# A change to a kernel

A Trainium2 kernel in raw Bass for eight cores. Each change is traced through the code before it is run; then its result is given, and at the end why.

## The reference

~~~python
import jax, jax.numpy as jnp
from jax import lax
import numpy as np
D_MODEL = 1024
BATCH = 8
SEQ = 2048
DEPTH = 1
MLA_HEADS = 8
MLA_NOPE = 64
MLA_ROPE = 32
MLA_V = 64
Q_LORA = 384
KV_LORA = 256
ROPE_THETA = 10000.0
SWA_HEADS = 8
SWA_KV_HEADS = 2
SWA_HEAD_DIM = 64
WINDOW = 128
Q_BLOCK = 128
D_FF = 4 * D_MODEL
EPS = 1e-6
MIX_WIDTH = MLA_HEADS * MLA_V + SWA_HEADS * SWA_HEAD_DIM
SWA_Q_COLS = SWA_HEADS * SWA_HEAD_DIM
SWA_KV_COLS = SWA_KV_HEADS * SWA_HEAD_DIM
IN_COLS = Q_LORA + KV_LORA + MLA_ROPE + SWA_Q_COLS + 2 * SWA_KV_COLS
N_MOD = 6
kernel_name = "hybrid_mla_swa_sink_alibi_sqrelu_adaln"
def rmsnorm(x, g):
    xf = x.astype(jnp.float32)
    y = xf * lax.rsqrt(jnp.mean(xf * xf, axis=-1, keepdims=True) + EPS)
    return (y * g.astype(jnp.float32)).astype(x.dtype)
def rope(x, pos):
    r = x.shape[-1]
    freqs = ROPE_THETA ** (-jnp.arange(0, r, 2, dtype=jnp.float32) / r)
    ang = pos[:, None] * freqs[None, :]
    cos = jnp.cos(ang)[None, :, None, :]
    sin = jnp.sin(ang)[None, :, None, :]
    xf = x.astype(jnp.float32)
    x1, x2 = xf[..., : r // 2], xf[..., r // 2:]
    out = jnp.concatenate([x1 * cos - x2 * sin, x1 * sin + x2 * cos], axis=-1)
    return out.astype(x.dtype)
def alibi_slopes(n):
    return jnp.asarray([2.0 ** (-8.0 * (h + 1) / n) for h in range(n)], dtype=jnp.float32)
def mla_group(q_lat, kv_lat, k_rope, g_qa, w_qb, g_kva, w_kvb):
    b, s, _ = q_lat.shape
    q = jnp.einsum('bsr,rhd->bshd', rmsnorm(q_lat, g_qa), w_qb)
    kv = jnp.einsum('bsr,rhd->bshd', rmsnorm(kv_lat, g_kva), w_kvb)
    pos = jnp.arange(s, dtype=jnp.float32)
    q_nope = q[..., :MLA_NOPE]
    q_pe = rope(q[..., MLA_NOPE:], pos)
    k_nope = kv[..., :MLA_NOPE]
    v = kv[..., MLA_NOPE:]
    k_pe = rope(k_rope[:, :, None, :], pos)[:, :, 0, :]
    scale = (MLA_NOPE + MLA_ROPE) ** -0.5
    nb = s // Q_BLOCK
    qn_b = q_nope.reshape(b, nb, Q_BLOCK, MLA_HEADS, MLA_NOPE).transpose(1, 0, 2, 3, 4)
    qp_b = q_pe.reshape(b, nb, Q_BLOCK, MLA_HEADS, MLA_ROPE).transpose(1, 0, 2, 3, 4)
    kpos = jnp.arange(s)
    def block(args):
        i, qn, qp = args
        sc = (jnp.einsum('bqhd,bkhd->bhqk', qn, k_nope).astype(jnp.float32)
              + jnp.einsum('bqhd,bkd->bhqk', qp, k_pe).astype(jnp.float32)) * scale
        qpos = i * Q_BLOCK + jnp.arange(Q_BLOCK)
        causal = kpos[None, :] <= qpos[:, None]
        sc = jnp.where(causal[None, None], sc, -jnp.inf)
        p = jax.nn.softmax(sc, axis=-1).astype(v.dtype)
        return jnp.einsum('bhqk,bkhd->bqhd', p, v)
    out = lax.map(block, (jnp.arange(nb), qn_b, qp_b))
    return out.transpose(1, 0, 2, 3, 4).reshape(b, s, MLA_HEADS * MLA_V)
def swa_group(q, k, v, sinks):
    b, s, _ = q.shape
    nb = s // Q_BLOCK
    grp = SWA_HEADS // SWA_KV_HEADS
    qb = q.reshape(b, nb, Q_BLOCK, SWA_KV_HEADS, grp, SWA_HEAD_DIM)
    kb = k.reshape(b, nb, Q_BLOCK, SWA_KV_HEADS, SWA_HEAD_DIM)
    vb = v.reshape(b, nb, Q_BLOCK, SWA_KV_HEADS, SWA_HEAD_DIM)
    zpad = jnp.zeros_like(kb[:, :1])
    kw = jnp.concatenate([jnp.concatenate([zpad, kb[:, :-1]], axis=1), kb], axis=2)
    vw = jnp.concatenate([jnp.concatenate([zpad, vb[:, :-1]], axis=1), vb], axis=2)
    sc = jnp.einsum('bnqkgd,bnjkd->bnkgqj', qb, kw).astype(jnp.float32) * (SWA_HEAD_DIM ** -0.5)
    qi = jnp.arange(Q_BLOCK)[:, None] + Q_BLOCK
    kj = jnp.arange(2 * Q_BLOCK)[None, :]
    dist = qi - kj
    blk = jnp.arange(nb)
    valid = ((dist >= 0) & (dist < WINDOW))[None] & ((blk[:, None, None] > 0) | (kj[None] >= Q_BLOCK))
    slopes = alibi_slopes(SWA_HEADS).reshape(SWA_KV_HEADS, grp)
    sc = sc - slopes[:, :, None, None] * dist.astype(jnp.float32)[None, None]
    sc = jnp.where(valid[None, :, None, None], sc, -jnp.inf)
    sink = jnp.broadcast_to(sinks.astype(jnp.float32).reshape(1, 1, SWA_KV_HEADS, grp, 1, 1),
                            sc.shape[:-1] + (1,))
    p = jax.nn.softmax(jnp.concatenate([sc, sink], axis=-1), axis=-1)[..., :-1]
    out = jnp.einsum('bnkgqj,bnjkd->bnqkgd', p.astype(v.dtype), vw)
    return out.reshape(b, s, SWA_Q_COLS)
def setup_inputs(seed: int = 0) -> dict:
    key = jax.random.key(seed)
    ks = jax.random.split(key, 20)
    n = jax.random.normal
    f32 = jnp.float32
    return {
        "x": n(ks[0], (BATCH, SEQ, D_MODEL), f32),
        "c": n(ks[1], (BATCH, D_MODEL), f32),
        "w_ada": n(ks[2], (DEPTH, D_MODEL, N_MOD * D_MODEL), f32) * D_MODEL ** -0.5,
        "b_ada": n(ks[3], (DEPTH, N_MOD * D_MODEL), f32) * 0.02,
        "norm_mix_g": 1.0 + 0.05 * n(ks[4], (DEPTH, D_MODEL), f32),
        "w_in": n(ks[5], (DEPTH, D_MODEL, IN_COLS), f32) * D_MODEL ** -0.5,
        "g_qa": 1.0 + 0.05 * n(ks[6], (DEPTH, Q_LORA), f32),
        "w_qb": n(ks[7], (DEPTH, Q_LORA, MLA_HEADS, MLA_NOPE + MLA_ROPE), f32) * Q_LORA ** -0.5,
        "g_kva": 1.0 + 0.05 * n(ks[8], (DEPTH, KV_LORA), f32),
        "w_kvb": n(ks[9], (DEPTH, KV_LORA, MLA_HEADS, MLA_NOPE + MLA_V), f32) * KV_LORA ** -0.5,
        "sinks": 0.5 * n(ks[10], (DEPTH, SWA_HEADS), f32),
        "w_o": n(ks[11], (DEPTH, MIX_WIDTH, D_MODEL), f32) * MIX_WIDTH ** -0.5,
        "norm_mlp_g": 1.0 + 0.05 * n(ks[12], (DEPTH, D_MODEL), f32),
        "w_up": n(ks[13], (DEPTH, D_MODEL, D_FF), f32) * D_MODEL ** -0.5,
        "w_down": n(ks[14], (DEPTH, D_FF, D_MODEL), f32) * D_FF ** -0.5,
        "final_g": 1.0 + 0.05 * n(ks[15], (D_MODEL,), f32),
    }
def reference(x, c, w_ada, b_ada, norm_mix_g, w_in, g_qa, w_qb, g_kva, w_kvb, sinks,
              w_o, norm_mlp_g, w_up, w_down, final_g):
    o1 = Q_LORA
    o2 = o1 + KV_LORA
    o3 = o2 + MLA_ROPE
    o4 = o3 + SWA_Q_COLS
    o5 = o4 + SWA_KV_COLS
    silu_c = jax.nn.silu(c)
    for l in range(DEPTH):
        mod = jnp.einsum('bd,de->be', silu_c, w_ada[l]) + b_ada[l]
        sh1, sc1, g1, sh2, sc2, g2 = jnp.split(mod[:, None, :], N_MOD, axis=-1)
        h = rmsnorm(x, norm_mix_g[l]) * (1.0 + sc1) + sh1
        proj = jnp.einsum('bsd,de->bse', h, w_in[l])
        y_mla = mla_group(proj[..., :o1], proj[..., o1:o2], proj[..., o2:o3],
                          g_qa[l], w_qb[l], g_kva[l], w_kvb[l])
        y_swa = swa_group(proj[..., o3:o4], proj[..., o4:o5], proj[..., o5:], sinks[l])
        mix = jnp.concatenate([y_mla, y_swa], axis=-1)
        x = x + g1 * jnp.einsum('bse,ed->bsd', mix, w_o[l])
        h = rmsnorm(x, norm_mlp_g[l]) * (1.0 + sc2) + sh2
        u = jnp.square(jax.nn.relu(jnp.einsum('bsd,df->bsf', h, w_up[l])))
        x = x + g2 * jnp.einsum('bsf,fd->bsd', u, w_down[l])
    return rmsnorm(x, final_g)
~~~

## The kernel

This version passes the check below. Parts that the changes do not touch are left out, as marked.

~~~python
import numpy as np
import concourse.bass as bass
import concourse.mybir as mybir
from concourse.bass_utils import run_bass_kernel_spmd
from contextlib import ExitStack
F32 = mybir.dt.float32
BF16 = mybir.dt.bfloat16
ALU = mybir.AluOpType
AF = mybir.ActivationFunctionType
T = 2048
D = 1024
NT = 16
KC = 8
NG = 4
EPS = 1e-6
NEG = -1.0e6
PH_ALL = "sa012x3yce"
def _sz(dt):
    return 2 if dt == BF16 else 4
class Alloc:
    def __init__(self, name, lo, hi, phases):
        self.name, self.lo, self.hi, self.phases = name, lo, hi, phases
        self.bufs = []
        self.overl = []
class Buf:
    __slots__ = ("name", "alloc", "w", "r", "dsem", "dcnt")
    def __init__(self, name, alloc=None):
        self.name, self.alloc = name, alloc
        self.w = None
        self.r = []
        self.dsem = None
        self.dcnt = 0
        if alloc is not None:
            alloc.bufs.append(self)
class Op:
    __slots__ = ("eng", "fn", "deps", "sig", "cnt", "dma", "dbuf", "dval")
    def __init__(self, eng, fn):
        self.eng, self.fn = eng, fn
        self.deps = []
        self.sig = False
        self.cnt = 0
        self.dma = False
        self.dbuf = None
        self.dval = 0
class Sched:
    ENGS = ["pe", "act", "dve", "pool", "sp"]
    def __init__(self):
        self.ops = {e: [] for e in self.ENGS}
        self.final = []
    def _add_dep(self, op, d, kind):
        if d is None or d is op:
            return
        if (not d.dma) and d.eng == op.eng:
            if op.eng == "pe" or op.eng == "sp":
                return
        op.deps.append((d, d.dbuf.dcnt if d.dma else 0))
# ... lines 57 to 74 left out
    def op(self, eng, fn, r=(), w=()):
        o = Op(eng, fn)
        self._collect(o, r, w)
        self.ops[eng].append(o)
        return o
    def dma(self, q, fn, key, r=(), w=()):
        o = Op(q, fn)
        o.dma = True
        o.dbuf = key
        self._collect(o, r, w)
        key.dcnt += 16
        o.dval = key.dcnt
        self.ops[q].append(o)
        return o
    def emit(self, nc, es, block, handles):
        sem_budget = [0]
        def newsem(name):
            sem_budget[0] += 1
            return es.enter_context(nc.semaphore(name))
        esem = {e: newsem("s_" + e) for e in ["pe", "act", "dve", "pool"]}
# ... lines 95 to 145 left out
        def _(h):
            run("pe", h)
        @block.scalar
        def _(h):
            run("act", h)
        @block.vector
        def _(h):
            run("dve", h)
        @block.gpsimd
        def _(h):
            run("pool", h)
        @block.sync
        def _(h):
            run("sp", h)
class Arena:
    def __init__(self, nbytes, plan):
        self.nbytes, self.plan = nbytes, plan
        self.allocs = []
        self.t = None
    def alloc(self, name, nbytes, phases):
        nbytes = (nbytes + 63) // 64 * 64
        lo = self.plan[name] if self.plan is not None else 0
        a = Alloc(name, lo, lo + nbytes, phases)
        if self.plan is not None:
            for o in self.allocs:
                if o.lo < a.hi and a.lo < o.hi:
                    assert not set(o.phases) & set(a.phases), (o.name, a.name)
                    o.overl.append(a)
                    a.overl.append(o)
        self.allocs.append(a)
        return a
# ... lines 177 to 223 left out
SBUF_BYTES = 207 * 1024
def build_program(plan=None):
    nc = bass.Bass("TRN2", target_bir_lowering=False)
    S = Sched()
    AR = Arena(SBUF_BYTES, plan)
    def din(name, shape, dt=F32):
        return nc.dram_tensor(name, list(shape), dt, kind="ExternalInput").ap()
# ... lines 231 to 244 left out
    out_d = nc.dram_tensor("out", [NG * 128, KC * 512], F32, kind="ExternalOutput").ap()
    es = ExitStack()
    with es:
        AR.t = es.enter_context(nc.sbuf_tensor("arena", [128, AR.nbytes // 2], BF16))
        PS = es.enter_context(nc.psum_tensor("ps", [128, 8, 512], F32))
        bankb = [Buf(f"bank{i}") for i in range(8)]
        def bk(i, rows=None, cols=None):
            r0, r1 = rows if rows else (0, 128)
            c0, c1 = cols if cols else (0, 512)
            return PS[r0:r1, i, c0:c1]
        def region(name, shape, dtype, phases):
            free = 1
            for s in shape[1:]:
                free *= s
            a = AR.alloc(name, free * _sz(dtype), phases)
            return a, AR.ap(a, shape, dtype)
        def tile1(name, shape, dtype, phases):
            a, v = region(name, shape, dtype, phases)
            return v, Buf(name, a)
        IDENTB, bIDENT = tile1("identb", [128, 128], BF16, PH_ALL)
        ONESB, bONES = tile1("onesb", [128, 128], BF16, PH_ALL)
        EPSC, bEPS = tile1("epsc", [128, 1], F32, PH_ALL)
        a_MOD, MODCOL = region("modcol", [128, 48], F32, PH_ALL)
        bMOD = [Buf(f"mod{j}", a_MOD) for j in range(24)]
        COLS, bCOLS = tile1("cols", [128, 96], F32, PH_ALL)
        CCOL, BADA, GQKV, SINK = COLS[:, 0:8], COLS[:, 8:56], COLS[:, 80:85], COLS[:, 88:96]
        GCOLS = COLS[:, 56:80].rearrange("p (a b) -> p a b", a=3, b=8)
# ... lines 272 to 280 left out
        WUP, bWUP, WDN, bWDN = [], [], [], []
        def mlp_weights(pu, pd):
            i = len(WUP)
            v, b = tile1(f"WUP{i}", [128, 8, 1024], BF16, pu)
            WUP.append(v)
            bWUP.append(b)
            v, b = tile1(f"WDN{i}", [128, 8, 1024], BF16, pd)
            WDN.append(v)
            bWDN.append(b)
# ... lines 290 to 294 left out
        SQ2, bSQ2 = [], []
        NSQ2 = 11
# ... lines 297 to 301 left out
        RX2, bRX2 = tile1("RX2", [128, 512], F32, "ce")
# ... lines 303 to 312 left out
        X1T, bX1, bX1D = [], [], []
# ... lines 314 to 320 left out
        UT, bUT = [], []
# ... lines 322 to 359 left out
        NQ = 10
# ... lines 361 to 382 left out
        NSQ = 6
# ... lines 384 to 399 left out
        TK = [LATF[:, i, :] for i in range(2)]
# ... lines 401 to 421 left out
        PSTR = AR.nbytes // 2
        arena_handle = AR.t
        def rap(off, dims, parts=128):
            return bass.AP(tensor=arena_handle, offset=off, ap=[[PSTR, parts]] + [list(d) for d in dims])
        def v_tile_out(t):
            return rap(V_E0[t // 4] + (t % 4) * 768, [[192, 4], [128, 2], [1, 64]])
        def vaug(t, h):
            return rap(V_E0[t // 4] + (t % 4) * 768 + (h // 2) * 192 + (0 if h % 2 == 0 else 64), [[1, 128]])
        def swv_tile_out(t):
            return rap(SWV_E0 + t * 192, [[128, 2], [1, 64]])
        def swvaug(t, kv):
            return rap(SWV_E0 + t * 192 + (0 if kv == 0 else 64), [[1, 128]])
        def bcast_row(d_ap, n):
            return bass.AP(tensor=d_ap.tensor, offset=d_ap.offset, ap=[[0, 128], [1, n]])
        def mm(bank, rows, cols, lhsT, rhs, start, stop, r):
            S.op("pe", lambda h: h.matmul(bk(bank, rows, cols), lhsT=lhsT, rhs=rhs, start=start, stop=stop),
                 r=r, w=[bankb[bank]])
        def rstd_rows(bank, dst, bdst, nf):
            S.op("act", lambda h: h.activation(out=dst, in_=bk(bank), func=AF.Ln, scale=1.0 / nf, bias=EPSC),
                 r=[bankb[bank], bEPS], w=[bdst])
            S.op("act", lambda h: h.activation(out=dst, in_=dst, func=AF.Exp, scale=-0.5), r=[bdst], w=[bdst])
        def copy_on(eng, out, in_, r, w):
            if eng == "act":
                S.op("act", lambda h: h.activation(out=out, in_=in_, func=AF.Copy), r=r, w=w)
            else:
                S.op(eng, lambda h: h.tensor_copy(out=out, in_=in_), r=r, w=w)
        def ada_dma(n2, slot):
            S.dma("pool", lambda h: h.dma_start(out=WAD[slot].rearrange("p a b -> p (a b)"),
                                                in_=wada_d[n2 * 128:(n2 + 1) * 128, :]), bWAD[slot], w=[bWAD[slot]])
        def ada_items(n2, slot, bank, nxt=None):
            items = []
            for half in range(2):
                def go(half=half):
                    for k in range(8):
                        mm(bank, None, (half, half + 1), WAD[slot][:, k, half * 128:(half + 1) * 128], SILU[:, k:k + 1],
                           k == 0, k == 7, [bSILU, bWAD[slot]])
                    if half == 1:
                        S.op("dve", lambda h: h.tensor_tensor(out=MODCOL[:, 2 * n2:2 * n2 + 2], in0=bk(bank, None, (0, 2)),
                                                              in1=BADA[:, 2 * n2:2 * n2 + 2], op=ALU.add),
                             r=[bankb[bank], bCOLS], w=[bMOD[n2]])
                        if nxt is not None:
                            ada_dma(nxt, slot)
# ... lines 464 to 466 left out
        def x_dma(G, after=()):
            for i in range(2):
                S.dma("sp", lambda h, i=i: h.dma_start(
                    out=XT[:, 4 * i:4 * i + 4, :].rearrange("p a b -> p (a b)"),
                    in_=xt_d[G * 128:(G + 1) * 128, i * 2048:(i + 1) * 2048]), bXD[i], r=list(after),
                      w=[bXD[i]] + bXT[4 * i:4 * i + 4])
        bankr = [Buf(f"bankr{i}") for i in range(8)]
        def x_square(k):
            S.op("act", lambda h: h.activation(out=SQX[k], in_=XT[:, k, :], func=AF.Square),
                 r=[bXD[k // 4], bXT[k]], w=[bSQX[k]])
        def x_sum(k, bank):
            mm(bank, None, None, ONESB, SQX[k], k == 0, k == 7, [bONES, bSQX[k]])
            if k == 7:
                rstd_rows(bank, RX, bRX, D)
        def x_scale(k, i=1):
            S.op("dve", lambda h: h.scalar_tensor_tensor(out=HTG[i][:, k, :], in0=XT[:, k, :], scalar=GC1[:, k:k + 1],
                                                         in1=RX, op0=ALU.mult, op1=ALU.mult),
                 r=[bXD[k // 4], bXT[k], bRX, bGC1], w=[bHTG[i][k]])
        class Rot:
            def __init__(self, banks):
                self.banks, self.i = banks, 0
            def next(self):
                b = self.banks[self.i % len(self.banks)]
                self.i += 1
                return b
# ... lines 492 to 497 left out
                def go(i=i, l=l, rr_=rr_, bufs=bufs):
                    if i == 0:
                        st["b"] = rot.next()
                    mm(st["b"], rows, cols, l, rr_, i == 0, i == n - 1, bufs)
                    if i == n - 1:
                        if hold[0] is None:
                            after(st["b"])
                        else:
                            hold[0].append(lambda: after(st["b"]))
                items.append(go)
            return items
        def proj(rot, blk, after, G):
            HT, bHT = HTG[min(G, 1)], bHTG[min(G, 1)]
            return group(rot, None, None, [(WIN[blk][:, k, :], HT[:, k, :], [bWIN[blk], bHT[k]]) for k in range(8)], after)
        def it(fs, cost=1.0, tag=None):
            return [(cost, f, tag if i == len(fs) - 1 else None) for i, f in enumerate(fs)]
        def swa_streams(G, rot):
            def plus(eng, out, in_, m, r, w):
                if eng == "act":
                    S.op("act", lambda h: h.activation(out=out, in_=in_, func=AF.Identity, bias=BCOL[:, m:m + 1]), r=r + [bBCOL], w=w)
                else:
                    S.op("dve", lambda h: h.tensor_scalar(out=out, in0=in_, scalar1=BCOL[:, m:m + 1], scalar2=None, op0=ALU.add),
                         r=r + [bBCOL], w=w)
            def swk_after(b):
                plus("act" if G == 0 else "dve", SWK[:, G * 512:(G + 1) * 512], bk(b), 5, [bankb[b]], [bSWK[G]])
            def swq_after(c4):
                def f(b):
                    plus("act" if c4 % 2 == 0 or G == 0 else "dve", SWQ[:, :, c4, :],
                         bk(b).rearrange("p (a b) -> p a b", a=4, b=128), 6 + c4, [bankb[b]], [bSWQ[c4]])
                return f
            def swv_after(t):
                def f(b):
                    S.op("dve", lambda h: h.tensor_tensor(
                        out=swv_tile_out(t), in0=bk(b, None, (0, 128)).rearrange("p (a b) -> p a b", a=2, b=64),
                        in1=BIASV.rearrange("p (a b) -> p a b", a=2, b=64), op=ALU.add), r=[bankb[b], bBIASV], w=[bSWV[t]])
                return f
# ... lines 534 to 543 left out
        def ada_stream(n2, rot):
            nxt = n2 + 2 if n2 + 2 < 24 else None
            st = {}
            def half(i):
                if i == 0:
                    st["it"] = ada_items(n2, n2 % 2, rot.next(), nxt)
                st["it"][i]()
            return [(2.5, lambda: half(0), None), (2.5, lambda: half(1), None)]
        def pool_sum(acc, bacc, sqs, bsqs, i, n):
            if i == 0:
                return
            first = (sqs[0], [bsqs[0]]) if i == 1 else (acc, [bacc])
            out = (sqs[1], [bsqs[1]]) if i == n - 1 else (acc, [bacc])
            S.op("pool", lambda h: h.tensor_tensor(out=out[0], in0=first[0], in1=sqs[1], op=ALU.add),
                 r=first[1] + [bsqs[1]], w=out[1])
        square_items = [(2.0, lambda k=k: x_square(k), None) for k in range(8)]
        def x_sum_stream(rot):
            st = {}
            def go(k):
                if k == 0:
                    st["b"] = rot.next()
                x_sum(k, st["b"])
            return it([lambda k=k: go(k) for k in range(8)])
        def csx_load(G):
            S.dma("sp", lambda h: h.dma_start(out=CSX, in_=csx_d[:, G * 512:(G + 1) * 512]), bCSX, w=[bCSX])
# ... lines 569 to 572 left out
                def f(b):
                    s = sq_ctr[0] % NSQ
                    sq_ctr[0] += 1
                    lat[m] = s
                    if m < 2 and G > 0:
                        S.op("dve", lambda h: h.tensor_scalar(out=LATF[:, m, :], in0=bk(b), scalar1=BCOL[:, m:m + 1], scalar2=None,
                                                              op0=ALU.add), r=[bankb[b], bBCOL], w=[bLF[m]])
                        S.op("pool", lambda h: h.tensor_tensor(out=SQ[s], in0=LATF[:, m, :], in1=LATF[:, m, :], op=ALU.mult),
                             r=[bLF[m]], w=[bSQ[s]])
                        return
                    if m < 2:
                        S.op("act", lambda h: h.activation(out=LATF[:, m, :], in_=bk(b), func=AF.Identity, bias=BCOL[:, m:m + 1]),
                             r=[bankb[b], bBCOL], w=[bLF[m]])
                    else:
                        S.op("dve", lambda h: h.tensor_scalar(out=QRAW[:, m - 2, :], in0=bk(b), scalar1=GQKV[:, m - 2:m - 1],
                                                              scalar2=BCOL[:, 10 + m:11 + m], op0=ALU.mult, op1=ALU.add),
                             r=[bankb[b], bCOLS, bBCOL], w=[bQR[m - 2], bankr[b]])
                    def square():
                        S.op("act", lambda h: h.activation(out=SQ[s], in_=bk(b), func=AF.Square, bias=BCOL[:, m:m + 1]),
                             r=[bankb[b], bBCOL] + ([bankr[b]] if m >= 2 else []), w=[bSQ[s]])
                    if G == 0 and m >= 2:
                        squares_later.append(square)
                    else:
                        square()
# ... lines 597 to 601 left out
                    def go(j=j, m=m):
                        if j == 0:
                            st["b"] = rot.next()
                        mm(st["b"], None, None, ONESB, SQ[lat[m]], j == 0, j == len(ms) - 1, [bONES, bSQ[lat[m]]])
                        if j == len(ms) - 1:
                            rstd_rows(st["b"], RR[i], bRR[i], nf)
                            then()
                    out.append(go)
                return out
            def kv_norm():
                for m in range(2):
                    S.op("dve", lambda h, m=m: h.scalar_tensor_tensor(out=KVN[:, m, :], in0=LATF[:, m, :], scalar=GQKV[:, 3 + m:4 + m],
                                                                      in1=RR[0], op0=ALU.mult, op1=ALU.mult),
                         r=[bLF[m], bRR[0], bCOLS], w=[bKN[m]])
            def q_norm():
                S.op("dve", lambda h: h.tensor_tensor(out=CSX, in0=CSX, in1=RR[1], op=ALU.mult),
                     r=[bCSX, bRR[1]], w=[bCSX])
            def rope_after(b):
                for i in range(2):
                    r0 = 64 + 32 * i
                    S.op("dve", lambda h, i=i, r0=r0: h.scalar_tensor_tensor(
                        out=TK[i][64:96, :], in0=bk(b, (r0, r0 + 32)), scalar=BCOL[r0:r0 + 32, 10:11], in1=CSX[r0:r0 + 32, :],
                        op0=ALU.add, op1=ALU.mult), r=[bankb[b], bCSX, bBCOL], w=[bTK[i]])
            def rope_add():
                for i in range(2):
                    r0 = 64 + 32 * i
                    S.op("dve", lambda h, r0=r0: h.tensor_tensor(out=KPE[r0:r0 + 32, :], in0=TK[0][64:96, :],
                                                                in1=TK[1][64:96, :], op=ALU.add),
                         r=bTK, w=[bKPE])
            def rope_copy(h0):
                for hh in range(h0, h0 + 4):
                    S.op("dve", lambda h, hh=hh: h.tensor_copy(out=K_[G][64:128, hh, :], in_=KPE[64:128, :]),
                         r=[bKPE], w=[bK[G][hh][1]])
            def k_after(hp):
                def f(b):
                    for half in range(2):
                        hh = 2 * hp + half
                        copy_on("dve" if half and G > 0 else "act", K_[G][0:64, hh, :], bk(b, (half * 64, half * 64 + 64)),
                                [bankb[b]], [bK[G][hh][0]])
                return f
            def v_after(t):
                def f(b):
                    copy_on("dve", v_tile_out(t), bk(b).rearrange("p (a b c) -> p a b c", a=4, b=2, c=64),
                            [bankb[b]], [bV[G][t % 4]])
                return f
            def q_after(hh):
                qs = (G * 8 + hh) % NQ
                def f(b):
                    S.op("dve", lambda h: h.tensor_tensor(out=QG[qs], in0=bk(b), in1=CSX, op=ALU.mult),
                         r=[bankb[b], bCSX], w=[bQG[qs]])
                return f
            def v_ones():
                S.op("pool", lambda h: h.memset(rap(V_E0[G] + 64, [[192, 16], [1, 64]]), 1.0), w=[bVones[G]])
# ... lines 655 to 668 left out
        def run_items(items):
            for _, f, _ in items:
                f()
# ... lines 672 to 685 left out
        def win_dma(blk):
            S.dma("pool", lambda h: h.dma_start(out=WIN[blk].rearrange("p a b -> p (a b)"),
                                                in_=win_d[blk * 128:(blk + 1) * 128, :]), bWIN[blk], w=[bWIN[blk]])
# ... lines 689 to 769 left out
        def bias_v(bank):
            for k in range(8):
                for i in range(2):
                    mm(bank, None, (0, 128), SHB[:, i, k, :], WIN[10][:, k, :], k == 0 and i == 0, k == 7 and i == 1,
                       [bSHB, bWIN[10]])
            S.op("dve", lambda h: h.tensor_copy(out=BIASV, in_=bk(bank, None, (0, 128))), r=[bankb[bank]], w=[bBIASV])
        ada_dma(8, 0)
        ada_dma(9, 1)
        MLA_SCALE = float(96 ** -0.5)
        SWA_SCALE = 0.125
        SPAIRS = [(0, 1), (2, 3)]
        OBANKS = [4, 5]
        LAG = 2
# ... lines 783 to 814 left out
        def emit_scores(u):
            u.pair = SPAIRS[ctr["sp"] % 2]
            ctr["sp"] += 1
            if u.kind == "mla":
# ... lines 819 to 828 left out
                for (idx, c0, c1) in u.msk:
                    b = u.pair[idx]
                    S.op("pe", lambda h, b=b, c0=c0, c1=c1: h.matmul(bk(b, None, (c0, c1)), lhsT=IDENTB, rhs=TRI[:, 0:c1 - c0],
                                                                     start=False, stop=True, skip_group_check=True),
                         r=[bIDENT, bTRI], w=[bankb[b]])
            else:
                n, kv = u.n, u.kv
                r0, r1 = kv * 64, kv * 64 + 64
                qv = SWQ[r0:r1, n % 4, :, :].rearrange("p a b -> p (a b)")
                for idx in ((0, 1) if n > 0 else (1,)):
                    tkt = n - 1 + idx
                    b = u.pair[idx]
                    mm(b, None, None, SWK[r0:r1, tkt * 128:(tkt + 1) * 128], qv, True, False, [bSWK[tkt // 4]] + bSWQ)
                    mm(b, None, None, IDENTB, SMASK[:, idx, kv, :], False, True, [bIDENT, bSM])
        def emit_exp(u):
            u.pt = p = ctr["pt"] % 3
            ctr["pt"] += 1
            if u.kind == "mla":
                i0, i1, c0, c1 = u.exp
                sc = MLA_SCALE
            else:
                i0, i1, c0, c1 = (0 if u.n > 0 else 1), 2, 0, 512
                sc = SWA_SCALE
            b0 = u.pair[0]
            if i1 - i0 == 2:
                S.op("act", lambda h: h.activation(out=PT[p][:, :, c0:c1], in_=PS[:, b0:b0 + 2, c0:c1], func=AF.Exp, scale=sc),
                     r=[bankb[b0], bankb[b0 + 1]], w=[bPT[p]])
            else:
                S.op("act", lambda h: h.activation(out=PT[p][:, i0, c0:c1], in_=bk(b0 + i0, None, (c0, c1)), func=AF.Exp, scale=sc),
                     r=[bankb[b0 + i0]], w=[bPT[p]])
        def norm_pair(nl, out_ap, in_num, in_ld, w):
            S.op("act", lambda h: h.activation(out=LD[nl], in_=LD[nl], func=AF.Exp, scale=-1.0), r=bLD[nl], w=bLD[nl])
            S.op("pool", lambda h: h.tensor_tensor(out=out_ap, in0=in_num, in1=in_ld, op=ALU.mult),
                 r=bNUM[nl] + bLD[nl], w=w)
        def emit_pv(u):
            p, ob = u.pt, u.ob
            if u.kind == "mla":
                for i, (j, idx, c0, c1, q0) in enumerate(u.pv):
                    S.op("pe", lambda h, j=j, idx=idx, c0=c0, c1=c1, q0=q0, st=u.first and i == 0,
                         sp_=u.last and i == len(u.pv) - 1: h.matmul(
                             bk(ob, None, (q0, q0 + c1 - c0)), lhsT=vaug(j, u.h), rhs=PT[p][:, idx, c0:c1], start=st, stop=sp_,
                             skip_group_check=True),
                         r=[bV[j // 4][j % 4], bVones[j // 4], bPT[p]], w=[bankb[ob]])
                if not u.last:
                    return
                odd = u.h % 2
# ... lines 875 to 878 left out
                u_dn = (0, 64) if odd else (64, 128)
                S.op("dve", lambda h: h.tensor_copy(out=NUM[nl][u_lo[0]:u_lo[1], :], in_=bk(ob, u_lo)),
                     r=[bankb[ob]], w=[bNUM[nl][odd]])
                def later():
                    S.op("act", lambda h: h.activation(out=LD[nl][u_lo[0]:u_lo[1], :], in_=bk(ob, u_dn), func=AF.Ln),
                         r=[bankb[ob]], w=[bLD[nl][odd]])
                    if odd:
                        hp = u.h // 2
                        norm_pair(nl, MIXT[u.G][:, hp, :], NUM[nl], LD[nl], [bMIXT[u.G][hp]])
                deferred.append(later)
            else:
                n, kv = u.n, u.kv
                idxs = (0, 1) if n > 0 else (1,)
                for ii, idx in enumerate(idxs):
                    tkt = n - 1 + idx
                    mm(ob, None, None, swvaug(tkt, kv), PT[p][:, idx, :], ii == 0, ii == len(idxs) - 1,
                       [bSWV[tkt], bSWVones, bPT[p]])
                if kv == 0:
# ... lines 897 to 899 left out
                dn = (0, 64) if kv else (64, 128)
                S.op("dve", lambda h: h.tensor_tensor(out=LD[nl][o[0]:o[1], :], in0=bk(ob, dn), in1=ESK[o[0]:o[1], :], op=ALU.add),
                     r=[bankb[ob], bESK], w=[bLD[nl][kv]])
                S.op("dve", lambda h: h.tensor_copy(out=NUM[nl][o[0]:o[1], :], in_=bk(ob, o)),
                     r=[bankb[ob]], w=[bNUM[nl][kv]])
                def later():
                    S.op("act", lambda h: h.activation(out=LD[nl], in_=LD[nl], func=AF.Ln), r=bLD[nl], w=bLD[nl])
                    q4 = lambda v: v.rearrange("p (g q) -> p g q", g=4, q=128)
                    norm_pair(nl, MIXT[u.G][:, 4:8, (n % 4) * 128:(n % 4 + 1) * 128], q4(NUM[nl]), q4(LD[nl]),
                              [bMIXT[u.G][4][n % 4]])
                if kv:
                    deferred.append(later)
        def load_up(q):
            s_ = q % 2
            for i in range(2):
                S.dma("pool", lambda h, i=i: h.dma_start(
                    out=WUP[s_][:, 4 * i:4 * i + 4, :].rearrange("p a b -> p (a b)"),
                    in_=wup_d[q * 128:(q + 1) * 128, i * 4096:(i + 1) * 4096]), bWUP[s_], w=[bWUP[s_]] if i == 0 else [])
        def load_down(q):
            s_ = q % 2
            for i in range(2):
                S.dma("pool", lambda h, i=i: h.dma_start(
                    out=WDN[s_][:, 4 * i:4 * i + 4, :].rearrange("p a b -> p (a b)"),
                    in_=wdn_d[q * 128:(q + 1) * 128, i * 4096:(i + 1) * 4096]), bWDN[s_], w=[bWDN[s_]] if i == 0 else [])
        def load_pass(q):
            load_up(q)
            load_down(q)
# ... lines 927 to 929 left out
        def run_deferred():
            while deferred:
                deferred.pop(0)()
        done = set()
        budget = [0.0]
        def pop():
            c, f, tag = filler.pop(0)
            f()
            if tag:
                done.add(tag)
            return c
        def fill(c):
            budget[0] += c
            while filler and budget[0] >= filler[0][0]:
                budget[0] -= pop()
        def need(tag):
            while tag not in done:
                pop()
                budget[0] = 0.0
        def push_unit(u, c):
            emit_scores(u)
            emit_exp(u)
            run_deferred()
            fill(c / 2)
            pending.append(u)
            if len(pending) > LAG:
                emit_pv(pending.pop(0))
            fill(c / 2)
# ... lines 958 to 960 left out
        def x1_dma(G):
            S.dma("sp", lambda h: h.dma_start(out=X1T[G].rearrange("p a b -> p (a b)"), in_=xt_d[G * 128:(G + 1) * 128, :]),
                  bX1D[G], w=[bX1D[G]] + bX1[G])
        def flat(ls):
            return [x for l in ls for x in l]
        def spread(pe, side):
            out, n, m, d = [], len(pe), len(side), 0
            for i, x in enumerate(pe):
                out.append(x)
                while d < m and (d + 1) * n <= (i + 1) * m:
                    out.append(side[d])
                    d += 1
            return out + side[d:]
        scale_items = [(3.5, lambda k=k: x_scale(k), None) for k in range(8)]
        done |= {("qp", 0, 0), ("qp", 0, 1)} | {("qp", g, h_) for g in range(1, NG) for h_ in range(8)}
        sq2 = {}
        sq2_ctr = [0]
        def square_of(G, k, eng="act", tree=False):
            s = sq2_ctr[0] % NSQ2
            sq2_ctr[0] += 1
            sq2[(G, k)] = s
            if eng == "act":
                S.op("act", lambda h: h.activation(out=SQ2[s], in_=X1T[G][:, k, :], func=AF.Square), r=[bX1[G][k]], w=[bSQ2[s]])
            else:
                S.op("pool", lambda h: h.tensor_tensor(out=SQ2[s], in0=X1T[G][:, k, :], in1=X1T[G][:, k, :], op=ALU.mult),
                     r=[bX1[G][k]], w=[bSQ2[s]])
            if tree:
                s0 = sq2[(G, max(k - 1, 0))]
                pool_sum(ACC2, bACC2, [SQ2[s0], SQ2[s]], [bSQ2[s0], bSQ2[s]], k, 8)
        def wo_items(G, rot, eng):
            mix = [([bMIXT[G][c]] if c < 4 else bMIXT[G][4]) for c in range(8)]
            items = []
            for fb in range(8):
                def after(b, fb=fb):
                    S.op("dve", lambda h: h.scalar_tensor_tensor(
                        out=X1T[G][:, fb, :], in0=bk(b), scalar=MODCOL[:, 16 + fb:17 + fb], in1=X1T[G][:, fb, :],
                        op0=ALU.mult, op1=ALU.add), r=[bankb[b], bMOD[8 + fb // 2], bX1D[G], bX1[G][fb]], w=[bX1[G][fb]])
                    square_of(G, fb, eng, tree=True)
                items += it(group(rot, None, None, [(WO[:, c, fb * 128:(fb + 1) * 128], MIXT[G][:, c, :], mix[c] + [bWO])
                                                    for c in range(8)], after))
            return items
        def c_wo(G, between=()):
            for i, (_, f, _) in enumerate(wo_items(G, rotC, "act")):
                if i % 8 == 0 and 3 <= i // 8 < 3 + len(between):
                    between[i // 8 - 3]()
                f()
        def adas(a, b):
            return [ada_stream(n2, rotB) for n2 in range(a, b)]
        for G in range(NG):
            swap = [(0.0, lambda G=G: csx_load(G + 1), None)]
            xnext = [(0.0, lambda G=G: x_dma(G + 2), None)] if G + 2 < NG else []
            scales = [[x] for x in scale_items]
            if G == 0:
                bq = [(5.0, lambda: bias_cols([6, 7, 8, 9], rotB.next()), None)]
                bv = [(5.0, lambda: bias_v(rotB.next()), None)]
                sq = [[x] for x in square_items]
                groups = [qp[2], qp[3]] + spread([bq, swq_[0]], sq[:4]) + spread([swq_[1], swq_[2]], sq[4:])
                groups += [x_sum_stream(rotB)] + spread([swq_[3], bv] + swv_ + qp[4:], scales) + [swap, xnext]
            else:
                k_, q_, v_ = swa_streams(G, rotB)
                groups = [swap] + [k_] + q_ + v_
                if G + 1 < NG:
                    groups += spread([[]] * 3, scales) + [xnext]
            if G + 1 < NG:
                lats, kvstat, kr, rope, qstat, kp, vp, qp = a_streams(G + 1, rotB)
                body = lats + [kvstat, kr, qstat] + rope
# ... lines 1027 to 1035 left out
            else:
                filler += flat(groups[1:])
                S.dma("pool", lambda h: h.dma_start(out=WO.rearrange("p a b -> p (a b)"), in_=wo_d), bWO, w=[bWO])
                x1_dma(0)
                filler.append((0.0, lambda: x1_dma(1), None))
                filler += wo_items(0, rotB, "pool")
            order = []
            for hp in range(4):
                for hh in (2 * hp, 2 * hp + 1):
                    order += mla_units(G, hh)
                ns = [hp] if 0 < G < NG - 1 else [[], [0], [1], [2, 3]][hp]
                for n_ in ns:
                    for kv in range(2):
# ... lines 1049 to 1052 left out
                        order.append(u)
            left = len(order)
            for u in order:
                need(("swa", u.n) if u.kind == "swa" else ("qp", G, u.h))
# ... lines 1057 to 1060 left out
        while pending:
            emit_pv(pending.pop(0))
            run_deferred()
        S.op("dve", lambda h: h.scalar_tensor_tensor(out=GC2, in0=MODCOL[:, 32:40], scalar=1.0, in1=GCOLS[:, 1, :],
                                                     op0=ALU.add, op1=ALU.mult), r=bMOD[16:20] + [bCOLS], w=[bGC2])
        for g in range(2, NG):
            x1_dma(g)
        load_pass(0)
        rotC = Rot([0, 1, 2, 3])
        rotS = Rot([4, 5])
        def sums(G, tree=False):
            b = rotS.next()
            for k in ((7,) if tree else range(8)):
                s = sq2[(G, k)]
                mm(b, None, None, ONESB, SQ2[s], tree or k == 0, k == 7, [bONES, bSQ2[s]])
            rstd_rows(b, RX2, bRX2, D)
        tmp_ctr = [0]
        def in_parts(first, one, n):
            def turn(i):
                if i == 0:
                    first()
                else:
                    for k in range((i - 1) * 8 // n, i * 8 // n):
                        one(k)
            return [lambda i=i: turn(i) for i in range(n + 1)]
        def c_norm(G):
            def one(k):
                t_ = tmp_ctr[0] % 3
                tmp_ctr[0] += 1
                S.op("dve", lambda h: h.scalar_tensor_tensor(
                    out=TMP[t_], in0=X1T[G][:, k, :], scalar=GC2[:, k:k + 1], in1=RX2, op0=ALU.mult, op1=ALU.mult),
                     r=[bX1[G][k], bGC2, bRX2], w=[bTMP[t_]])
                S.op("act", lambda h: h.activation(out=H2T[G][:, k, :], in_=TMP[t_], func=AF.Identity,
                                                   bias=MODCOL[:, 24 + k:25 + k]),
                     r=[bTMP[t_], bMOD[12 + k // 2]], w=[bH2[G][k]])
            return in_parts(lambda: sums(G, True), one, 4)
        rotU = Rot([0, 1, 2, 3])
        rotD = Rot([4, 5, 6, 7])
        rt_ctr = [0]
        def mlp_up(q, G):
            s_, us = q % 2, (q * 4 + G) % 2
            for fc in range(8):
                b = rotU.next()
                for k in range(8):
                    mm(b, None, None, WUP[s_][:, k, fc * 128:(fc + 1) * 128], H2T[G][:, k, :], k == 0, k == 7,
                       [bWUP[s_], bH2[G][k]])
                rs = rt_ctr[0] % 3
                rt_ctr[0] += 1
                S.op("act", lambda h, b=b, rs=rs: h.activation(out=TMP[rs], in_=bk(b), func=AF.Relu), r=[bankb[b]], w=[bTMP[rs]])
                S.op("act", lambda h, rs=rs, fc=fc: h.activation(out=UT[us][:, fc, :], in_=TMP[rs], func=AF.Square),
                     r=[bTMP[rs]], w=[bUT[us][fc]])
        def mlp_down(q, G, between=()):
            s_, us = q % 2, (q * 4 + G) % 2
            for fb in range(8):
                if 3 <= fb < 3 + len(between):
                    between[fb - 3]()
                b = rotD.next()
                for fc in range(8):
                    mm(b, None, None, WDN[s_][:, fc, fb * 128:(fb + 1) * 128], UT[us][:, fc, :], fc == 0, fc == 7,
                       [bWDN[s_], bUT[us][fc]])
                S.op("dve", lambda h, b=b, fb=fb: h.scalar_tensor_tensor(
                    out=X1T[G][:, fb, :], in0=bk(b), scalar=MODCOL[:, 40 + fb:41 + fb], in1=X1T[G][:, fb, :],
                    op0=ALU.mult, op1=ALU.add), r=[bankb[b], bMOD[20 + fb // 2], bX1[G][fb]], w=[bX1[G][fb]])
                if q == 3:
                    square_of(G, fb, tree=G < NG - 1)
                    if G == NG - 1 and fb % 3 == 2:
                        S.op("act", lambda h, fb=fb: h.activation(out=X1T[G][:, fb, :], in_=X1T[G][:, fb, :], func=AF.Copy,
                                                                  scale=GCOLS[:, 2, fb:fb + 1]),
                             r=[bX1[G][fb], bCOLS], w=[bX1[G][fb]])
        def final(G):
            last = G == NG - 1
            def one(k):
                if last and k % 3 == 2:
                    S.op("pool", lambda h: h.tensor_tensor(out=X1T[G][:, k, :], in0=X1T[G][:, k, :], in1=RX2, op=ALU.mult),
                         r=[bX1[G][k], bRX2], w=[bX1[G][k]])
                else:
                    S.op("dve", lambda h: h.scalar_tensor_tensor(
                        out=X1T[G][:, k, :], in0=X1T[G][:, k, :], scalar=GCOLS[:, 2, k:k + 1], in1=RX2, op0=ALU.mult, op1=ALU.mult),
                         r=[bX1[G][k], bCOLS, bRX2], w=[bX1[G][k]])
                k0 = k if last else k - 1
                if last or k % 2:
                    od = S.dma("sp", lambda h: h.dma_start(
                        out=out_d[G * 128:(G + 1) * 128, k0 * 512:(k + 1) * 512],
                        in_=X1T[G][:, k0:k + 1, :].rearrange("p a b -> p (a b)")), bX1[G][k], r=bX1[G][k0:k + 1])
                    S.final.append(od)
            return in_parts(lambda: sums(G, not last), one, 4)
        for G in range(1, NG):
            c_wo(G, c_norm(G - 1))
        load_pass(1)
        mlp_up(0, 0)
        for f in c_norm(NG - 1):
            f()
        seq = [(q, G) for q in range(4) for G in range(NG)]
        for i, (q, G) in enumerate(seq):
            if i + 1 < len(seq):
                mlp_up(*seq[i + 1])
            mlp_down(q, G, final(G - 1) if q == 3 and G > 0 else ())
            if G == NG - 1 and q + 2 < 4:
                load_pass(q + 2)
        for f in final(NG - 1):
            f()
        block = es.enter_context(nc.Block())
        S.emit(nc, es, block, None)
    return nc
def _host_consts():
    identf = np.eye(128, dtype=np.float32)
    i = np.arange(32)
    freqs = 10000.0 ** (-(i % 16).astype(np.float64) / 16.0)
    ang = freqs[:, None] * np.arange(T, dtype=np.float64)[None, :]
    sgn = np.where(i < 16, -1.0, 1.0)[:, None]
    csx = np.concatenate([np.ones((64, T)), np.cos(ang), np.sin(ang) * sgn], axis=0).astype(np.float32)
    tk = np.arange(128)[:, None]
    tq = np.arange(128)[None, :]
    tri = np.where(tk <= tq, 0.0, NEG)
    tri = np.concatenate([tri, tri], axis=1).astype(np.float32)
    smask = np.zeros((128, 2, 2, 4, 128), dtype=np.float32)
    for kv in range(2):
        for g in range(4):
            h = kv * 4 + g
            slope = 2.0 ** (-(h + 1))
            d_own = (tq - tk).astype(np.float64)
            d_prev = (128 + tq - tk).astype(np.float64)
            smask[:, 1, kv, g, :] = np.where(tk <= tq, -slope * d_own * 8.0, NEG)
            smask[:, 0, kv, g, :] = np.where(tk > tq, -slope * d_prev * 8.0, NEG)
    return identf, csx, tri, smask.reshape(128, 2048)
def _tiles(w, nblk, bc):
    c = w.shape[0] // 128
    return np.ascontiguousarray(w.reshape(c, 128, nblk, bc).transpose(2, 1, 0, 3).reshape(nblk * 128, c * bc))
_NC_CACHE = {}
def kernel(x, c, w_ada, b_ada, norm_mix_g, w_in, g_qa, w_qb, g_kva, w_kvb, sinks,
           w_o, norm_mlp_g, w_up, w_down, final_g):
    f = lambda a: np.ascontiguousarray(np.asarray(a, dtype=np.float32))
    x, c = f(x), f(c)
    w_in0 = f(w_in)[0]
    o3 = 672
    swq = w_in0[:, o3:o3 + 512].reshape(D, 2, 4, 64).transpose(0, 2, 1, 3).reshape(D, 512)
    kr = w_in0[:, 640:672]
    win_l = np.concatenate([w_in0[:, 384:640], w_in0[:, 0:384], w_in0[:, o3 + 512:o3 + 640], swq, w_in0[:, o3 + 640:1440]], axis=1)
    winr_l = np.concatenate([kr, kr[:, 16:32], kr[:, 0:16]], axis=1)
    wqb0 = f(w_qb)[0]
    wqb_l = np.concatenate([wqb0[:, :, 0:96], wqb0[:, :, 80:96], wqb0[:, :, 64:80]], axis=2).reshape(384, 1024)
    wkvb0 = f(w_kvb)[0]
    wkv_l = np.concatenate([wkvb0[:, :, 0:64].reshape(256, 512), wkvb0[:, :, 64:128].reshape(256, 512)], axis=1)
    wo0 = f(w_o)[0]
    wo_swa = wo0[512:].reshape(2, 4, 64, D).transpose(1, 0, 2, 3).reshape(512, D)
    wo_l = np.concatenate([wo0[:512], wo_swa], axis=0)
    wdn_l = f(w_down)[0].reshape(4, 8, 128, 1024).transpose(0, 2, 1, 3).reshape(512, 8192)
    identf, csx, tri, smask = _host_consts()
    col = lambda a: f(a).reshape(-1, 128).T
    shared = {
        "wada": _tiles(f(w_ada)[0], 24, 256), "win": _tiles(win_l, 11, 128),
        "winr": _tiles(winr_l, 1, 64), "wqb": _tiles(wqb_l, 1, 1024), "wkv": _tiles(wkv_l, 1, 1024),
# ... lines 1213 to 1216 left out
    for b in range(8):
        m = dict(shared)
        m["xt"] = np.ascontiguousarray(x[b].reshape(NG, 512, KC, 128).transpose(0, 3, 2, 1).reshape(NG * 128, KC * 512))
        cols = np.zeros((128, 96), dtype=np.float32)
        cols[:, 0:8] = c[b].reshape(8, 128).T
# ... lines 1222 to 1226 left out
        in_maps.append(m)
    if "nc" not in _NC_CACHE:
        _NC_CACHE["nc"] = build_program(place(build_program(), SBUF_BYTES))
    nc = _NC_CACHE["nc"]
    res = run_bass_kernel_spmd(nc, in_maps, core_ids=list(range(8)))
    outs = []
    for b in range(8):
        o = np.asarray(res.results[b]["out"], dtype=np.float32).reshape(NG, 128, KC, 512)
        outs.append(o.transpose(0, 3, 2, 1).reshape(T, D))
    return np.stack(outs, axis=0)
~~~

## The check

Each version is built for the chip and then run in the instruction-level simulator with its race detector on. The run must end, and the outputs must be finite and agree with the reference within bounds. A version can fail by a data race, a semaphore race, a deadlock, NaN or inf, wrong values, a read of memory that it has not written, or a refusal by the build. The simulator fills memory that was never written with NaN and refuses most reads of bytes that still belong to an earlier tile.

## Change 1, to the kernel above

~~~diff
--- before.py
+++ after.py
@@ -1122,28 +1122,82 @@
                     out=X1T[G][:, fb, :], in0=bk(b), scalar=MODCOL[:, 40 + fb:41 + fb], in1=X1T[G][:, fb, :],
                     op0=ALU.mult, op1=ALU.add), r=[bankb[b], bMOD[20 + fb // 2], bX1[G][fb]], w=[bX1[G][fb]])
                 if q == 3:
-                    square_of(G, fb, tree=G < NG - 1)
-                    if G == NG - 1 and fb % 3 == 2:
-                        S.op("act", lambda h, fb=fb: h.activation(out=X1T[G][:, fb, :], in_=X1T[G][:, fb, :], func=AF.Copy,
-                                                                  scale=GCOLS[:, 2, fb:fb + 1]),
-                             r=[bX1[G][fb], bCOLS], w=[bX1[G][fb]])
+                    square_of(G, fb, tree=True)
         def final(G):
-            last = G == NG - 1
+            shared = G == NG - 2
             def one(k):
-                if last and k % 3 == 2:
+                if shared and k % 2:
+                    S.op("act", lambda h: h.activation(out=X1T[G][:, k, :], in_=X1T[G][:, k, :], func=AF.Copy,
+                                                       scale=GCOLS[:, 2, k:k + 1]), r=[bX1[G][k], bCOLS], w=[bX1[G][k]])
                     S.op("pool", lambda h: h.tensor_tensor(out=X1T[G][:, k, :], in0=X1T[G][:, k, :], in1=RX2, op=ALU.mult),
                          r=[bX1[G][k], bRX2], w=[bX1[G][k]])
                 else:
                     S.op("dve", lambda h: h.scalar_tensor_tensor(
                         out=X1T[G][:, k, :], in0=X1T[G][:, k, :], scalar=GCOLS[:, 2, k:k + 1], in1=RX2, op0=ALU.mult, op1=ALU.mult),
                          r=[bX1[G][k], bCOLS, bRX2], w=[bX1[G][k]])
-                k0 = k if last else k - 1
-                if last or k % 2:
+                if k % 2:
                     od = S.dma("sp", lambda h: h.dma_start(
-                        out=out_d[G * 128:(G + 1) * 128, k0 * 512:(k + 1) * 512],
-                        in_=X1T[G][:, k0:k + 1, :].rearrange("p a b -> p (a b)")), bX1[G][k], r=bX1[G][k0:k + 1])
+                        out=out_d[G * 128:(G + 1) * 128, (k - 1) * 512:(k + 1) * 512],
+                        in_=X1T[G][:, k - 1:k + 1, :].rearrange("p a b -> p (a b)")), bX1[G][k], r=bX1[G][k - 1:k + 1])
                     S.final.append(od)
-            return in_parts(lambda: sums(G, not last), one, 4)
+            return in_parts(lambda: sums(G, True), one, 4)
+        bXH = [[Buf(f"XH{k}_{i}", bX1[NG - 1][0].alloc) for i in range(2)] for k in range(8)]
+        bRXH = [Buf(f"RXH{i}", bRX2.alloc) for i in range(2)]
+        def last_down(q, G, between):
+            s_, us = q % 2, (q * 4 + G) % 2
+            sq0 = sq2_ctr[0]
+            sq2_ctr[0] += 8
+            slots = [(sq0 + k) % NSQ2 for k in range(8)]
+            rs = [4, 5]
+            bSQH = [[Buf(f"SQH{k}_{i}", bSQ2[slots[k]].alloc) for i in range(2)] for k in range(8)]
+            def norm(i):
+                c0, c1 = i * 256, i * 256 + 256
+                def total():
+                    b = rotS.next()
+                    for k in range(8):
+                        mm(b, None, (c0, c1), ONESB, SQ2[slots[k]][:, c0:c1], k == 0, k == 7, [bONES, bSQH[k][i]])
+                    S.op("act", lambda h: h.activation(out=RX2[:, c0:c1], in_=bk(b, None, (c0, c1)), func=AF.Ln, scale=1.0 / D, bias=EPSC),
+                         r=[bankb[b], bEPS], w=[bRXH[i]] + ([] if i else [bRX2]))
+                    S.op("act", lambda h: h.activation(out=RX2[:, c0:c1], in_=RX2[:, c0:c1], func=AF.Exp, scale=-0.5),
+                         r=[bRXH[i]], w=[bRXH[i]])
+                def one(k):
+                    if k % 3 == 2:
+                        S.op("pool", lambda h: h.tensor_tensor(out=X1T[G][:, k, c0:c1], in0=X1T[G][:, k, c0:c1], in1=RX2[:, c0:c1],
+                                                               op=ALU.mult), r=[bXH[k][i], bRXH[i]], w=[bXH[k][i]])
+                    else:
+                        S.op("dve", lambda h: h.scalar_tensor_tensor(
+                            out=X1T[G][:, k, c0:c1], in0=X1T[G][:, k, c0:c1], scalar=GCOLS[:, 2, k:k + 1], in1=RX2[:, c0:c1],
+                            op0=ALU.mult, op1=ALU.mult), r=[bXH[k][i], bCOLS, bRXH[i]], w=[bXH[k][i]])
+                    if k % 2:
+                        od = S.dma("sp", lambda h: h.dma_start(
+                            out=out_d[G * 128:(G + 1) * 128, :].rearrange("p (k t) -> p k t", k=8)[:, k - 1:k + 1, c0:c1],
+                            in_=X1T[G][:, k - 1:k + 1, c0:c1]), bXH[k][i], r=[bXH[k - 1][i], bXH[k][i]])
+                        S.final.append(od)
+                return in_parts(total, one, 4)
+            def half(i, between):
+                c0, c1 = i * 256, i * 256 + 256
+                for fb in range(8):
+                    if 1 <= fb < 1 + len(between):
+                        between[fb - 1]()
+                    b = rotD.next()
+                    for fc in range(8):
+                        mm(b, None, (c0, c1), WDN[s_][:, fc, fb * 128:(fb + 1) * 128], UT[us][:, fc, c0:c1], fc == 0, fc == 7,
+                           [bWDN[s_], bUT[us][fc]])
+                    S.op("dve", lambda h, b=b, fb=fb: h.scalar_tensor_tensor(
+                        out=X1T[G][:, fb, c0:c1], in0=bk(b, None, (c0, c1)), scalar=MODCOL[:, 40 + fb:41 + fb],
+                        in1=X1T[G][:, fb, c0:c1], op0=ALU.mult, op1=ALU.add),
+                         r=[bankb[b], bMOD[20 + fb // 2], bX1[G][fb]], w=[bXH[fb][i]] + ([] if i else [bX1[G][fb]]))
+                    S.op("act", lambda h, fb=fb: h.activation(out=SQ2[slots[fb]][:, c0:c1], in_=X1T[G][:, fb, c0:c1], func=AF.Square),
+                         r=[bXH[fb][i]], w=[bSQH[fb][i]] + ([] if i else [bSQ2[slots[fb]]]))
+                    if fb % 3 == 2:
+                        S.op("act", lambda h, fb=fb: h.activation(out=X1T[G][:, fb, c0:c1], in_=X1T[G][:, fb, c0:c1], func=AF.Copy,
+                                                                  scale=GCOLS[:, 2, fb:fb + 1]),
+                             r=[bXH[fb][i], bCOLS], w=[bXH[fb][i]])
+            half(0, between)
+            between = norm(0)
+            half(1, between)
+            for f in norm(1):
+                f()
         for G in range(1, NG):
             c_wo(G, c_norm(G - 1))
         load_pass(1)
@@ -1154,11 +1208,12 @@
         for i, (q, G) in enumerate(seq):
             if i + 1 < len(seq):
                 mlp_up(*seq[i + 1])
+            if i + 1 == len(seq):
+                last_down(q, G, final(G - 1))
+                break
             mlp_down(q, G, final(G - 1) if q == 3 and G > 0 else ())
             if G == NG - 1 and q + 2 < 4:
                 load_pass(q + 2)
-        for f in final(NG - 1):
-            f()
         block = es.enter_context(nc.Block())
         S.emit(nc, es, block, None)
     return nc
~~~

### Trace

1. The hunks, in order.
- `mlp_down`, q == 3: every call uses `square_of(..., tree=True)`. The act gain copy for group 3 leaves this function.
- `final(G)`: for G = 2 (`shared`), odd k go act Copy by `GCOLS`, then pool multiply by `RX2`. Stores always cover two k, and `sums(G, True)` is always used.
- New `bXH[8][2]` on the allocation of `bX1[3]`, and new `bRXH[2]` on that of `RX2`.
- New `last_down`: group 3 at q = 3 in column halves 0:256 and 256:512, with `bSQH`, eight SQ2 slots, rotD banks 4..7, rotS banks 4 and 5, and half-width stores.
- Main loop: the last trip calls `last_down(3, 3, final(2))` and breaks. The trailing `final(NG - 1)` goes.

2. Coverage of work. `seq` has 16 entries. Trips 0..14 still call `mlp_up` of the next entry, so UT for (3,3) is made at trip 14, with us = 15 % 2 = 1. `last_down` computes the same us = 1 and s_ = 1. Trip 15 issues final(2) in half 0. Final(0) and final(1) come through `mlp_down` at G = 1 and 2. `mlp_down(3, 3)` is never called, so `tree=True` touches only groups 0..2, which already had it. All four groups are stored.

3. final(2), k = 1. Can act scale X before its square is read? The square came from `square_of` in `mlp_down(3, 2)`, on act, with r = `bX1[2][1]`. The Copy writes `bX1[2][1]`. `_add_dep` skips same-engine dependencies only for pe and sp, so act keeps this one. `_collect` is left out; the write list names the shared buffer. Pool then reads `bX1[2][1]` and `bRX2` and yields x·g·rstd, the same product as before. The store reads `bX1[2][0:2]`. Pool's operands are SBUF only, so that is legal. Closed.

4. SQ2 slots. Let s be `sq0`. Group 2 took s-8..s-1, which mod 11 is s+3..s+10. The new slots are s..s+7. Does `sums(2, True)` lose its total? The total is in the slot of (2,7), s-1 = s+10, outside s..s+7. Slots s+3..s+7 held squares (2,0)..(2,4), read by pool's tree. Group 1's total was in s-9 = s+2, read by PE. In half 0 the square names `bSQ2[slots[fb]]` in w, so act waits for those readers.

5. Half 1's squares name only `bSQH[fb][1]` and write columns 256:512 of the same slots. Is the old pool or PE read of those columns ordered? Act's half-0 square for that slot already waited for it, and the half-1 square is later on act. The Trainium skill gives that queue as strict FIFO, and a wait stands in front of the earlier instruction, so the old read had completed. This is closed by `+ ([] if i else [bSQ2[slots[fb]]])`.

6. X1T group 3, half 0, fb = 0. DVE reads and writes columns 0:256 with r = `bX1[3][0]` and w = `bXH[0][0]`, `bX1[3][0]`. It waits for the q = 2 DVE writer and all old readers (c_norm on DVE, squares). Half 1, fb = 0 reads columns 256:512 with r = `bX1[3][0]`, whose last writer is now the half-0 op on DVE, so it waits for that op. Those columns' real writer was the q = 2 op, which completed before the half-0 op. Old readers were waited for there too. fb = 7 is the same.

7. After the update of (fb, i): the act square reads `bXH[fb][i]`; for fb = 2, 5 the act Copy writes it after that read. In `norm(i).one(k)`, k = 2, 5 go to pool and the rest to DVE with the gain as scalar. Is a gain doubled or missed? Gain by Copy is at fb % 3 == 2 and multiply-only is at k % 3 == 2, the same set {2, 5}. The DVE write of k = 0 names `bXH[0][i]`, so it waits for act's square. Closed.

8. Could norm(0), running inside half 1, touch half-1 data? norm(0) uses columns 0:256 and `bXH[k][0]`; half 1 uses 256:512. The bytes are disjoint. All half-0 updates and squares are appended before norm(0) begins, so each `bXH[k][0]` has its writer. norm(1) follows the whole of half 1.

9. RX2. final(2) has five parts, run at fb = 1..5 of half 0, all before norm(0). `total` for i = 0 has w = `bRXH[0]` and `bRX2`, so act waits for DVE and pool readers of the old RX2 across its full width. `total` for i = 1 writes columns 256:512 with only `bRXH[1]`, but is later on act than that wait. Its readers take `bRXH[1]`, after Exp. The Exp depends on the Ln by the same name. norm(0)'s readers are on columns 0:256, so no byte is shared.

10. PSUM. In half 1 at fb = 1, `total` takes a bank from rotS (4 or 5) and issues all eight matmuls and both activations before `rotD.next()`. No second group opens inside it. Every matmul writes `bankb[b]` and every evacuation reads `bankb[b]`, both names being whole banks, so a later start waits for the DVE or act read. The skill's PSUM material says first_mm clears a whole bank's bits; only an evacuated group loses them. Columns 0:256 or 256:512 of a 512-column fp32 bank are in bounds, and input and output are both 256 wide.

11. Stores. `out_d[384:512, :]` is [128, 4096]; split with k = 8 it is [128, 8, 512], and the slice is [128, 2, 256]. The source slice `X1T[3][:, k-1:k+1, c0:c1]` has the same shape. Dim 0 alone carries partitions, and runs are 1024 bytes. The pairs (0,1), (2,3), (4,5), (6,7) in both halves cover the output once. Reads name both `bXH[k-1][i]` and `bXH[k][i]`; for k = 3 this includes pool's k = 2. Every store joins `S.final`.

12. Semaphores. Is the total raised? The old group 3 used eight store keys, `bX1[3][0..7]`. The new one uses `bXH[1,3,5,7][0,1]`, also eight, one store each, so no key has two DMAs in flight. `emit` is left out; a count by key is unchanged.

13. Closures and scope. `c0`, `c1` are locals of each `norm` or `half` call; `b` in `total` is a local assigned once; lambdas in loops bind `b` and `fb` by default arguments. `k` is a parameter of `one`. `rs` is unused. `between = norm(0)` rebinds a local after half 0 used the parameter. Nothing late-bound is changed.

14. Space and cycles. No new region is allocated: the new Bufs attach to existing Allocs, so the plan is the same size. Is a cycle possible? Each recorded dependency points to an op appended earlier, and engine lists are in append order, so none can form in the printed part. `place` and the X1T/SQ2 declarations are left out; using `.alloc` rests on these Bufs having one, which region-built views suggest.

15. Weighing. No fault was followed to a failure. The riskiest new access is half 1's write of the old full-width regions (SQ2, RX2, X1T columns 256:512) under names with no history. It is closed by the `[] if i else [...]` terms, which make half 0 on the same in-order engine take the old buffer's waits. The remaining doubt is in the unseen `_collect` and `emit`. The forecast is a pass.

Verdict before the run: it passes the check (chance of passing: 88 in 100).

### Result

The version passed the check. It also gave the right result on a Trainium2 chip.

## Why change 1 passed

A near version gave wrong values:

~~~text
output 0 (8, 2048, 1024): relative error 5.248e-01 (under 2e-2 is asked for); farthest at (6, 1900, 528): 9.466835975646973 for -6.474727630615234
~~~

From that version to this one:

~~~diff
--- before.py
+++ after.py
@@ -1175,5 +1175,5 @@
                         S.final.append(od)
                 return in_parts(total, one, 4)
-            for i in range(2):
+            def half(i, between):
                 c0, c1 = i * 256, i * 256 + 256
                 for fb in range(8):
@@ -1194,6 +1194,8 @@
                                                                   scale=GCOLS[:, 2, fb:fb + 1]),
                              r=[bXH[fb][i], bCOLS], w=[bXH[fb][i]])
-                between = norm(i)
-            for f in between:
+            half(0, between)
+            between = norm(0)
+            half(1, between)
+            for f in norm(1):
                 f()
         for G in range(1, NG):
~~~

The version holds because each half's columns belong to one call. `S.op` only stores a lambda; the engines' code is built later in `S.emit`. The lambdas in the down pass bind `fb`, and `b` where they use it, by default arguments, but not `c0, c1`. Inside `def half(i, between):` the line `c0, c1 = i * 256, i * 256 + 256` makes a fresh pair per call, so half 0's lambdas keep 0 and 256.

The near version set the pair in `for i in range(2):` inside `last_down`. There all stored lambdas share one pair, left at 256 and 512. `mm` received `(c0, c1)` and the sliced operands at once, so half 0's matmuls still wrote columns 0:256. Its DVE update, square and gain `Copy` used 256:512. So columns 0:256 of the last group missed their last down-projection update, and 256:512 got a second one from bank columns that half 0's matmuls had not written, with the gain `Copy` doubled for fb 2 and 5.

The message fits: token 1900 is column 364 of group 3, inside 256:512, and feature 528 is k = 4. It reports wrong values and names no line; the closure rule comes from the code and Python. The change passed in the simulator and gave the right result on the chip.

The trace in hindsight. The forecast was right. Step 13 decided it: "`c0`, `c1` are locals of each `norm` or `half` call" is the exact property whose loss made the near version fail. The trace gave it a short line, and step 15 ranked the writes under new buffer names as the riskiest place instead; those are closed as steps 5, 6 and 9 say. Steps 3, 12 and 14 leaned on the left-out `_collect`, `emit`, `place` and declarations of X1T and SQ2; the result settles that dependencies, semaphores, `.alloc` and space worked out for this version.

To carry over. When a scheduler stores lambdas and runs them later, and a change splits work into column halves, check for each name in a lambda whether it is bound per call or default argument, or shared by a loop; arguments passed at once, as to `mm`, can keep the right half while the lambdas beside them do not.
